# A change to a kernel

A Trainium2 kernel in raw Bass. Each change is traced through the code before it is run; then its result is given, and at the end why.

## The inputs

From the reference program:

~~~python
D_MODEL = 1024
BATCH = 1
SEQ = 512
DEPTH = 2
DEC_BATCH = 8
DEC_SEQ = 8
PAST_LEN = 1024
PAGE_SIZE = 128
HEAD_DIM = 64
N_HEADS_FOX = D_MODEL // (2 * HEAD_DIM)
N_HEADS_DIFF = D_MODEL // (4 * HEAD_DIM)
DIFF_VDIM = 2 * HEAD_DIM
FOX_WIDTH = N_HEADS_FOX * HEAD_DIM
DIFF_QK_WIDTH = N_HEADS_DIFF * 2 * HEAD_DIM
DIFF_V_WIDTH = N_HEADS_DIFF * DIFF_VDIM
L0_KV_WIDTH = FOX_WIDTH + DIFF_QK_WIDTH
N_HEADS_DSA = D_MODEL // HEAD_DIM
N_KV_DSA = N_HEADS_DSA // 4
IDX_HEADS = 4
IDX_DIM = 64
TOPK_MAX = 256
D_FF = ((8 * D_MODEL + 3 * 256 - 1) // (3 * 256)) * 256
ROPE_THETA = 10000.0
Q_BLOCK = 128
LAMBDA_INIT = 0.8 - 0.6 * math.exp(-0.3 * 0)
FORGET_BIAS_CENTER = 2.0
EPS = 1e-6
L0_WIDTHS = (FOX_WIDTH, FOX_WIDTH, FOX_WIDTH, N_HEADS_FOX, DIFF_QK_WIDTH, DIFF_QK_WIDTH, DIFF_V_WIDTH)
L1_WIDTHS = (N_HEADS_DSA * HEAD_DIM, N_KV_DSA * HEAD_DIM, N_KV_DSA * HEAD_DIM, IDX_HEADS * IDX_DIM, IDX_DIM, IDX_HEADS)
kernel_name = 'hybrid_fox_diff_dsa_step'
~~~

The reference program's inputs, by name, type and shape:

~~~text
x_prompt: float32 [1, 512, 1024]
x_sample: float32 [8, 8, 1024]
cache_l0_k: float32 [80, 128, 1024]
cache_l0_v: float32 [80, 128, 1024]
cache_l0_logf: float32 [80, 128, 8]
cache_l1_k: float32 [80, 128, 4, 64]
cache_l1_v: float32 [80, 128, 4, 64]
cache_l1_kidx: float32 [80, 128, 64]
page_table: int32 [8, 8]
attn_norm0: float32 [1024]
w_in0: float32 [1024, 3080]
b_f0: float32 [8]
qn_fox0: float32 [64]
kn_fox0: float32 [64]
qn_diff0: float32 [64]
kn_diff0: float32 [64]
lam_q1_0: float32 [64]
lam_k1_0: float32 [64]
lam_q2_0: float32 [64]
lam_k2_0: float32 [64]
subln0: float32 [128]
w_out0: float32 [1024, 1024]
ffn_norm0: float32 [1024]
w_gate0: float32 [1024, 2816]
w_up0: float32 [1024, 2816]
w_down0: float32 [2816, 1024]
attn_norm1: float32 [1024]
w_in1: float32 [1024, 1860]
qn_dsa1: float32 [64]
kn_dsa1: float32 [64]
w_out1: float32 [1024, 1024]
ffn_norm1: float32 [1024]
w_gate1: float32 [1024, 2816]
w_up1: float32 [1024, 2816]
w_down1: float32 [2816, 1024]
~~~

## The kernel

This version passes the check below. Parts that the changes do not touch are left out, as marked.

~~~python
from contextlib import ExitStack
import math
import numpy as np
import concourse.bass as bass
from concourse import mybir
P = 128
D_MODEL, SEQ, DEC_BATCH, DEC_SEQ = 1024, 512, 8, 8
PAST_LEN, PAGE_SIZE, HEAD_DIM = 1024, 128, 64
N_PAGES = PAST_LEN // PAGE_SIZE
SAMP = DEC_BATCH * DEC_SEQ
TOK = SEQ + SAMP
WIDE = TOK + SAMP
PT = SEQ // P
NT = PT + 1
KC = D_MODEL // P
D_FF = ((8 * D_MODEL + 3 * 256 - 1) // (3 * 256)) * 256
FC = D_FF // P
HALF = HEAD_DIM // 2
FOX = D_MODEL // (2 * HEAD_DIM)
DIFF = D_MODEL // (4 * HEAD_DIM)
HEADS = 16
KVH = 4
IDXH = 4
KEYS = PAST_LEN + DEC_SEQ
BANK = 512
# ... lines 26 to 28 left out
NEG = -1e30
TAKEN = -3e38
K_PROMPT, K_SAMPLE = min(256, SEQ // 4), min(256, KEYS // 4)
ALU = mybir.AluOpType
ACT = mybir.ActivationFunctionType
AX = mybir.AxisListType.X
# ... lines 35 to 42 left out
    shape = list(ap.shape)
# ... lines 44 to 46 left out
    cols, at = [], {}
# ... lines 48 to 51 left out
        at[name] = (sum(c.shape[1] for c in cols), a.shape[1])
# ... lines 53 to 83 left out
    def __init__(self, eng, sem, before=0):
        self.eng, self.sem, self.before, self.n = eng, sem, before, 0
    def ok(self, ins):
        self.n += 1
        return ins.then_inc(self.sem, 1)
    def wait(self):
        self.eng.wait_ge(self.sem, self.before + self.n)
# ... lines 91 to 95 left out
        self.K, self.tiles, self.issued, self.counts, self.landed = K, [], 0, [0, 0], []
# ... lines 97 to 123 left out
    def lo(self, dve, n, count_more=0):
# ... lines 125 to 164 left out
        self.nc, self.K, self.gain, self.rows_ready, self.banks = nc, K, gain, rows_ready, banks
        names = ("squared", "mean_ok", "rstd_ok", "scaled", "turned", "out_act", "out_dve", "gain_in")
        self.S = {x: K.sem(f"{tag}_{x}") for x in names}
# ... lines 168 to 209 left out
        for half in range(2):
# ... lines 211 to 220 left out
        for half in range(2):
# ... lines 222 to 226 left out
        for u, src, hi, _, _ in self.pieces(t):
# ... lines 228 to 230 left out
        for u, src, hi, lo, below in self.pieces(t):
# ... lines 232 to 236 left out
def load_and_norm(nc, K, gain, tag):
    rows_in = [K.sem(f"rows_landed_{t}") for t in range(NT)]
    const, small = K.sem("const_landed"), K.sem("small_landed")
    W = K.weights
# ... lines 241 to 316 left out
        self.p, self.t, self.rows = part, t, rows_of(t)
        self.norm = self.head = self.ready = self.copy = None
def project(nc, K, parts, tag, side=None):
    names = ("multiplied", "squared", "mean_ok", "rstd_ok", "gained", "psum_free", "roped", "scaled", "turned",
             "tables", "turned_out", "copied", "chain", "copies_stored", "passed", "lower_out", "whole")
    S = {n: K.sem(f"{tag}_{n}") for n in names}
    stored = [K.sem(f"{tag}_stored_{i}") for i in range(3)]
# ... lines 324 to 329 left out
        it = Item(p, t)
# ... lines 331 to 350 left out
    for it in info:
        it.store_before = None
# ... lines 353 to 356 left out
    W = K.weights
# ... lines 358 to 360 left out
        for n, _ in p.tiles[:-1]:
# ... lines 362 to 366 left out
        for n, _ in p.tiles[:-1] if t == 0 else p.tiles[-1:] if t == NT - 1 else ():
# ... lines 368 to 371 left out
    for i, it in enumerate(info):
# ... lines 373 to 376 left out
    with ExitStack() as mem:
# ... lines 378 to 451 left out
        def _(act):
            def turn_out(it):
# ... lines 454 to 456 left out
                for j, (_, dst, scale) in enumerate(todo):
                    src = K.ps[:, 6 + it.head % 2, j * P:j * P + n]
# ... lines 459 to 475 left out
            for b in range(len(parts)):
                now = info[b * NT:(b + 1) * NT]
# ... lines 478 to 539 left out
        def _(dve):
            s = Steps(dve, S["chain"])
# ... lines 542 to 603 left out
            def rotate(i, src):
# ... lines 605 to 621 left out
                if p.heads == 5 * HEAD_DIM:
                    for e in range(2):
                        at, other = (p.heads - HEAD_DIM + x * HALF for x in (e, 1 - e))
# ... lines 625 to 664 left out
class ForgetGates:
    CUTS = (0, 2 * P, TOK)
    def __init__(self, nc, K, mem, rows):
        self.nc, self.K, self.rows = nc, K, rows
# ... lines 669 to 671 left out
        self.S = {n: K.sem("gates_" + n) for n in names}
# ... lines 673 to 675 left out
        self.low, self.e = sb("low", [P, NT, FOX]), sb("e", [P, NT, FOX])
# ... lines 677 to 682 left out
        self.prod = sb("prod", [P, HEAD_DIM])
# ... lines 684 to 689 left out
    def place(self, a, b):
        self.by_gate = [x[0:FOX, 0:self.CUTS[h + 1] - self.CUTS[h]] for h, x in enumerate((a, b))]
    def tensor(self, pe, slot):
        K, S = self.K, self.S
# ... lines 694 to 704 left out
        if slot == 4:
            pe.wait_ge(S["copied"], 2)
            for t in range(NT):
                n, half = rows_of(t), int(t * P >= self.CUTS[1])
                at = t * P - self.CUTS[half]
# ... lines 710 to 728 left out
        K, S = self.K, self.S
# ... lines 730 to 744 left out
    def gpsimd(self, pool):
        K = self.K
        pool.indirect_dma_start(self.page_logf, None, K.cache_l0_logf.rearrange("n k h -> n (k h)"),
                                bass.IndirectOffsetOnAxis(ap=K.page_rows[:, 0:1], axis=0)).then_inc(self.S["pages_in"], 16)
# ... lines 749 to 753 left out
        K, S = self.K, self.S
        s = self.chain = Steps(dve, S["chain"])
# ... lines 756 to 764 left out
        for half in range(2):
            dve.wait_ge(S["multiplied"], half + 1)
            dve.tensor_copy(self.by_gate[half], self.BY_GATE[half]).then_inc(S["copied"], 1)
    def vector(self, dve, b, x):
        K, S, s = self.K, self.S, self.chain
# ... lines 770 to 795 left out
        if (b, x) == (2, 0):
# ... lines 797 to 801 left out
            s.wait()
            dve.tensor_copy(self.total[:, :], self.page_cum[:, :, PAGE_SIZE - 1]).then_inc(S["scanned"], 1)
        if (b, x) == (3, 0):
            dve.wait_ge(S["summed"], 2)
            s.ok(dve.tensor_copy(self.carry[SAMP:2 * SAMP, :], self.CARRY))
            s.wait()
# ... lines 808 to 812 left out
        if (b, x) == (3, 1):
# ... lines 814 to 816 left out
            s.wait()
# ... lines 818 to 821 left out
            s.wait()
    def sync(self, sp, i):
        K, S, scr = self.K, self.S, self.K.fox_rows
        if i == 4:
            sp.wait_ge(S["logf_ok"], 2)
            for t in range(NT):
                sp.dma_start(self.rows(t), K.logf[0:rows_of(t), t, :]).then_inc(S["stored"], 16)
# ... lines 829 to 836 left out
    def end_sync(self, sp):
        sp.wait_ge(self.S["stored"], 16 * NT)
        sp.wait_ge(self.S["scratch"], 16 * (1 + DEC_BATCH))
def prompt_attention(nc, K, tag, q_at, k_at, v_at, gates, mask, mixed, sample_top=None, early_keys=None, retired=(), prompt_top=None):
    names = ("scored", "shifted", "exped", "summed", "scaled", "blended", "turned_0", "turned_1", "out_0", "out_1",
             "weighed", "read_out", "finished", "chain")
    S = {n: K.sem(f"{tag}_{n}") for n in names}
    turned, out = (S["turned_0"], S["turned_1"]), (S["out_0"], S["out_1"])
    PAIRS = HEADS // 2
# ... lines 846 to 849 left out
    with ExitStack() as mem:
# ... lines 851 to 861 left out
        def _(pe):
            def scores(u):
# ... lines 864 to 892 left out
            def weigh(u):
# ... lines 894 to 905 left out
                for j in range(qt + 1):
                    for i in range(1 if mixed(p) else 2):
                        rows = slice(0, P) if mixed(p) else slice(i * HEAD_DIM, (i + 1) * HEAD_DIM)
# ... lines 909 to 923 left out
        def _(act):
# ... lines 925 to 943 left out
            def finish(u):
                p, qt = units[u]
                if qt == PT - 1:
                    act.wait_ge(S["weighed"], u + 1)
                    act.activation(K.att[:, p, 0:SEQ], O, ACT.Copy)\
                       .then_inc(S["finished"] if mixed(p) else S["read_out"], 1)
            for x in range(n + 3):
                if x < n:
                    exps(x)
                if 2 <= x < n + 2:
# ... lines 954 to 962 stand in the diff
                    if mixed(p):
                        pool.wait_ge(S["exped"], 2 * u + 1)
                        pool.wait_ge(S["summed"], u + 1)
                        pool.tensor_scalar(keys_of(u, 0), keys_of(u, 0), scale[:, 2 * u:2 * u + 1], None, ALU.mult)\
                            .then_inc(S["scaled"], 1)
        @block.vector
        def _(dve):
            s = Steps(dve, S["chain"])
            def top(u):
                dve.wait_ge(S["scored"], u + 1)
                a = 2 * (u % 2)
# ... lines 974 to 981 stand in the diff
                if mixed(units[u][0]):
                    dve.wait_ge(S["summed"], u + 1)
                    s.ok(dve.tensor_scalar(scale[:, 2 * u + 1:2 * u + 2], scale[:, 2 * u + 1:2 * u + 2],
                                           K.minus_lam[:, 0:1], None, ALU.mult))
            def blend(u):
                if mixed(units[u][0]):
                    dve.wait_ge(S["scaled"], n_mixed[u + 1])
                    s.wait()
                    dve.scalar_tensor_tensor(out=keys_of(u, 0), in0=keys_of(u, 1), scalar=scale[:, 2 * u + 1:2 * u + 2],
                                             in1=keys_of(u, 0), op0=ALU.mult, op1=ALU.add).then_inc(S["blended"], 1)
            def finish(u):
                p, qt = units[u]
                if not mixed(p) and qt == PT - 1:
                    dve.wait_ge(S["read_out"], n_plain[u + 1] // PT)
                    dve.wait_ge(S["weighed"], u + 1)
                    dve.tensor_tensor(K.att[:, p, 0:SEQ], K.att[:, p, 0:SEQ], R, ALU.mult).then_inc(S["finished"], 1)
# ... lines 998 to 1019 left out
class EarlyKeys:
    def __init__(self, nc, K, tag, cache_k, first_at):
        self.nc, self.K, self.cache_k = nc, K, cache_k
        self.k_in = [K.sem(f"{tag}_k_in_{j}") for j in range(N_PAGES)]
# ... lines 1024 to 1033 left out
class HeadNorm:
    def __init__(self, K, name, views, squares, sums, banks):
        self.K, self.views, self.squares, self.banks = K, views, squares, banks
        names = ("squared", "summed", "mean_ok", "rstd_ok", "spread", "normed")
        self.S = {x: K.sem(f"{name}_{x}") for x in names}
# ... lines 1039 to 1056 left out
    def mean(self, dve):
        dve.wait_ge(self.S["summed"], 1)
        dve.tensor_scalar(self.norm[:, 0, :], self.sums, 1.0 / P, EPS, ALU.mult, ALU.add).then_inc(self.S["mean_ok"], 1)
# ... lines 1060 to 1075 left out
    def apply(self, dve):
        for k in range(self.n):
# ... lines 1078 to 1081 left out
            dve.scalar_tensor_tensor(out=view, in0=view, scalar=self.K.subln_col8[:, 0:1], in1=scale,
                                     op0=ALU.mult, op1=ALU.mult).then_inc(self.S["normed"], 1)
    def done(self, eng):
        eng.wait_ge(self.S["normed"], self.n)
def sample_attention(nc, K, tag, cache_k, cache_v, new_v, row_bias, bias_sel, width, chunks, fill_q, new_k, new_mask,
# ... lines 1087 to 1090 left out
    S = {n: K.sem(f"{tag}_{n}") for n in names}
    k_in = [K.sem(f"{tag}_k_in_{j}") for j in range(N_PAGES)] if early is None else early.k_in
    v_in = [K.sem(f"{tag}_v_in_{j}") for j in range(N_PAGES)]
# ... lines 1094 to 1100 left out
    with ExitStack() as mem:
# ... lines 1102 to 1126 left out
        SC, NEWS, NEWT, O = K.ps[:, 2:4, :], K.ps[:, 4, 0:DEC_SEQ], K.ps[0:DEC_SEQ, 4, P:2 * P], K.ps[:, 7, 0:vw]
# ... lines 1128 to 1169 left out
        def _(pe):
# ... lines 1171 to 1188 left out
            def scores(b):
# ... lines 1190 to 1251 left out
        def kt_out(eng, i, b):
# ... lines 1253 to 1257 left out
            src = K.ps[:, i % 2, :].rearrange("p (c n) -> p c n", c=len(cs))
# ... lines 1259 to 1297 left out
        def _(dve):
            s0 = Steps(dve, S["chain"])
# ... lines 1300 to 1304 left out
            STEPS = 7 + (0 if coef is None else 1)
# ... lines 1306 to 1356 left out
                s = Steps(dve, S["chain"], b * STEPS + 1)
# ... lines 1358 to 1368 left out
            s = Steps(dve, S["chain"], LAST * STEPS + 1)
# ... lines 1370 to 1374 left out
def selected_attention(nc, K, cache_k, cache_v, new_v, fill_q, new_k, out, early):
# ... lines 1376 to 1378 left out
    S = {n: K.sem("s1_" + n) for n in names}
    k_in = [early.k_in, [K.sem(f"s1_k_in_1_{j}") for j in range(N_PAGES)]]
    v_in = [[K.sem(f"s1_v_in_{s}_{h}") for h in range(2)] for s in range(2)]
    WIDTH, CHUNKS, UNITS = 256, 2, N_PAGES // 2
    VW = WIDTH // 4
    rows4 = [slice(32 * i, 32 * i + 32) for i in range(4)]
    with ExitStack() as mem:
# ... lines 1386 to 1401 left out
        def news_of(b):
            at = VW + DEC_SEQ * (b % 2)
# ... lines 1404 to 1407 left out
        def _(sp):
# ... lines 1409 to 1424 left out
            now, later = ids(0), ids(1)
            load_k(1, later)
            load_v(0, now)
            for b in range(1, B):
                now = later
# ... lines 1430 to 1434 left out
        def _(pe):
# ... lines 1436 to 1450 left out
            def scores(b):
# ... lines 1452 to 1524 left out
        def kt_out(eng, b, i):
# ... lines 1526 to 1530 left out
            src = K.ps[:, i % 2, :].rearrange("p (c n) -> p c n", c=CHUNKS)
# ... lines 1532 to 1536 left out
        def _(act):
            def exp(b, x):
# ... lines 1539 to 1544 left out
                c0, c1, src = ((0, BANK, scores_of(b)[:, 0, :]), (BANK, PAST_LEN, scores_of(b)[:, 1, :]),
# ... lines 1546 to 1571 left out
        def _(dve):
            s = Steps(dve, S["chain"])
# ... lines 1574 to 1578 left out
            def shift(b):
                at = st[:, b % 2, :]
# ... lines 1581 to 1589 left out
            def sums(b):
                at = st[:, b % 2, :]
# ... lines 1592 to 1634 left out
def add_product(nc, K, tag, lhs_at, tiles, split=False, gain=None, store=None, subln=False):
    W = K.weights
# ... lines 1637 to 1641 left out
    for half in range(2):
        for tile, _ in tiles[half][:-1]:
# ... lines 1644 to 1648 left out
    with ExitStack() as mem:
# ... lines 1650 to 1666 left out
        def _(pe):
            for half in range(2):
                first, last = tiles[half][0][1][0], tiles[half][-1][1][-1]
                for tile, chunks in tiles[half]:
                    W.ready(pe, tile)
                    hi, lo = (x[:, 0:len(chunks) * BANK].rearrange("p (k n) -> p k n", n=BANK)
# ... lines 1673 to 1699 left out
        def _(act):
            if heads is not None:
                heads.square(act)
            if split:
                for c in range(KC):
                    act.activation(K.feat_hi[:, c, 0:SEQ], K.att[:, c, 0:SEQ], ACT.Copy).then_inc(hi_ok, 1)
                if heads is not None:
                    heads.done(act)
                act.activation(K.feat_hi[:, :, SEQ:TOK], K.att[:, :, SEQ:TOK], ACT.Copy).then_inc(hi_ok, 1)
# ... lines 1709 to 1728 left out
        def _(dve):
            if split:
                for c in range(KC):
                    dve.wait_ge(hi_ok, c + 1)
                    dve.tensor_tensor(K.feat_lo[:, c, 0:SEQ], K.att[:, c, 0:SEQ], K.feat_hi[:, c, 0:SEQ].bitcast(F32),
                                      ALU.subtract).then_inc(lo_ok, 1)
# ... lines 1735 to 1740 left out
                dve.tensor_tensor(K.feat_hi[:, :, TOK:WIDE], K.att[:, :, SEQ:TOK], K.feat_hi[:, :, SEQ:TOK].bitcast(F32),
                                  ALU.subtract).then_inc(lo_ok, 1)
            if late is not None:
                W.lo(dve, late)
            def add(item):
# ... lines 1746 to 1748 left out
                if t == PT:
                    dve.tensor_tensor(dst, dst, K.ps[0:SAMP, item % 8, :], ALU.add).then_inc(upper, 1)
                    dve.wait_ge(upper, half + 1)
                    dve.tensor_tensor(dst, dst, K.ps[SAMP:2 * SAMP, item % 8, :], ALU.add).then_inc(added, 1)
                else:
                    dve.tensor_tensor(dst, dst, K.ps[:, item % 8, :], ALU.add).then_inc(added, 1)
# ... lines 1755 to 1774 left out
def gate_up(nc, K, tag, act_hi, act_lo, first, n_chunks, pages=None):
    S = {n: K.sem(f"{tag}_{n}") for n in ("multiplied", "silu_ok", "up_ok", "hi_ok", "chunk_ok")}
    W = K.weights
    late = W.take_late()
    W.leave(first + n_chunks + 1)
    H = TOK // 2
# ... lines 1781 to 1784 left out
    with ExitStack() as mem:
        silu = mem.enter_context(nc.sbuf_tensor(f"{tag}_silu", [P, 2, 2, H], F32))
        prod = mem.enter_context(nc.sbuf_tensor(f"{tag}_prod", [P, 2, 2, H], F32))
# ... lines 1788 to 1794 left out
        def at(buf, n, stride, first, count):
# ... lines 1796 to 1808 left out
        def _(pe):
            def step(n, x, i):
                tile = first + x
                W.ready(pe, first, n)
                hi, lo = (v.rearrange("p (a k n) -> p a k n", a=2, k=KC) for v in W.parts_of(tile))
                pe.wait_ge(S["up_ok"], n + 1)
                for g in range(2):
                    for hf in range(2):
                        for k in range(KC):
                            cols = slice(hf * H, (hf + 1) * H)
                            ins = three_passes(pe, K.ps[:, 4 * x + 2 * g + hf, 0:H],
                                               (hi[:, g, k, :], lo[:, g, k, :]),
                                               (K.feat_hi[:, k, cols], K.feat_lo[:, k, cols]), k == 0, k == KC - 1)
                ins.then_inc(S["multiplied"], 1)
            every_chunk(pe, step)
        @block.scalar
        def _(act):
            def step(n, x, i):
                act.wait_ge(S["multiplied"], n + 1)
                act.wait_ge(S["up_ok"], n + 1)
                act.activation(silu[:, x, :, :], K.ps[:, 4 * x:4 * x + 2, 0:H], ACT.Silu).then_inc(S["silu_ok"], 1)
                if i is None:
                    if n < n_chunks - 1:
                        W.hi(act, first + n + 2)
                else:
                    W.hi(act, first + x + 2, i * 32)
                act.wait_ge(S["up_ok"], n + 3)
                act.activation(at(act_hi, n, WIDE, 0, TOK), flat(x), ACT.Copy).then_inc(S["hi_ok"], 1)
# ... lines 1837 to 1840 left out
        def _(dve):
            dve.sem_inc(S["up_ok"], 2)
            def step(n, x, i):
                dve.wait_ge(S["silu_ok"], n + 1)
                dve.wait_ge(S["chunk_ok"], n + 1)
                dve.tensor_tensor(prod[:, x, :, :], silu[:, x, :, :], K.ps[:, 4 * x + 2:4 * x + 4, 0:H], ALU.mult)\
                   .then_inc(S["up_ok"], 1)
                if i is None:
                    if n < n_chunks - 1:
                        W.lo(dve, first + n + 2)
                else:
                    W.lo(dve, first + x + 2, i * 2)
                dve.wait_ge(S["hi_ok"], n + 1)
                dve.wait_ge(S["up_ok"], n + 3)
                dve.tensor_tensor(at(act_hi, n, WIDE, TOK, SAMP), flat(x)[:, SEQ:TOK],
                                  at(act_hi, n, WIDE, SEQ, SAMP).bitcast(F32), ALU.subtract)
                dve.tensor_tensor(at(act_lo, n, SEQ, 0, SEQ), flat(x)[:, 0:SEQ],
                                  at(act_hi, n, WIDE, 0, SEQ).bitcast(F32), ALU.subtract).then_inc(S["chunk_ok"], 1)
            dve.sem_inc(S["chunk_ok"], 2)
            if late is not None:
                W.lo(dve, late)
            every_chunk(dve, step)
# ... lines 1863 to 1888 stand in the diff
        self.rows = mem.enter_context(nc.sbuf_tensor("kidx_pages", [P, DEC_BATCH, N_PAGES, HEAD_DIM], F32))
        self.landed = nc.alloc_semaphore(name="kidx_pages_landed")
    def load(self, sp, first, last):
        K = self.K
        for n in range(first, last):
            pid = sp.value_load(K.pages[0:1, n:n + 1], min_val=0, max_val=K.cache_l1_kidx.shape[0] - 1)
            sp.dma_start(self.rows[:, n // N_PAGES, n % N_PAGES, :], K.cache_l1_kidx[ds(pid, 1), :, :]
                         .rearrange("a k d -> (a k) d")).then_inc(self.landed, 16)
class PromptTop:
    ROUNDS = K_PROMPT // 8
    WITH_SCORES = 5
    def __init__(self, nc, K, mem):
        self.K = K
        self.prompt = mem.enter_context(nc.sbuf_tensor("select_prompt", [P, 3, SEQ], F32))
        self.best = mem.enter_context(nc.sbuf_tensor("select_best", [P, 3, 8], F32))
        self.views = [self.prompt[:, qt - 1, 0:(qt + 1) * P] for qt in range(1, PT)]
        self.chain, self.mask_ok = K.sem("select_chain"), K.sem("select_mask_ok")
# ... lines 1906 to 1908 left out
    def rounds(self, dve, count):
        s = self.s
        for _ in range(count):
            s.wait()
            for i, v in enumerate(self.views):
                s.ok(dve.max(self.best[:, i, :], v))
            s.wait()
# ... lines 1916 to 1918 left out
    def vector(self, dve, b, x):
        if b < 2 and x == NT:
            self.rounds(dve, 3)
        if b == 2 and x == NT:
            self.rounds(dve, 1)
            self.s.wait()
# ... lines 1925 to 1927 left out
    def masks(self, dve):
        K = self.K
        dve.tensor_copy(K.query_bf[:, :], K.c("query_sel")[0:DEC_SEQ, :])
        dve.tensor_copy(K.mask[:, 0, 0:P], K.c("causal")).then_inc(self.mask_ok, 1)
        for i, v in enumerate(self.views):
            to_mask(dve, K.mask[:, i + 1, 0:(i + 2) * P], v).then_inc(self.mask_ok, 1)
    def masks_ready(self, pe):
        pe.wait_ge(self.mask_ok, PT)
def score_keys(nc, K, top, sample_top, kidx_pages):
    names = ("kidx_turned", "kt_ok", "p_scored", "p_relu", "p_ok", "s_scored", "s_relu", "s_mixed", "chain",
             "weights_in", "weights_out", "q_ok", "mix_ok")
    S = {n: K.sem("scores_" + n) for n in names}
    GROUP = 4
    with ExitStack() as mem:
# ... lines 1942 to 1951 left out
        NEWS, NEWO = K.ps[:, 0, 0:DEC_SEQ], K.ps[0:32, 3, 0:DEC_SEQ]
        @block.sync
        def _(sp):
            sp.dma_start(K.idx_weights, K.wi[0:SAMP, PT, :]).then_inc(S["weights_out"], 16)
            sp.wait_ge(S["weights_out"], 16)
            by = K.idx_weights.rearrange("(g b q) h -> b h q g", g=2, b=GROUP)
            with nc.allow_non_contiguous_dma(reason="256 words"):
                for b in range(GROUP):
                    for h in range(IDXH):
                        at = 32 * b + DEC_SEQ * h
                        sp.dma_start(wt[at:at + DEC_SEQ, :], by[b, h]).then_inc(S["weights_in"], 16)
        @block.tensor
        def _(pe):
            for u, (qt, h) in enumerate(p_units):
                if u >= 4:
                    pe.wait_ge(S["p_relu"], u - 3)
                lo = (h % 2) * HEAD_DIM
# ... lines 1969 to 1978 left out
            def scores(g):
# ... lines 1980 to 1984 left out
                for j in range(N_PAGES):
                    lo = (j % 2) * HEAD_DIM
                    for x in range(GROUP):
                        b = GROUP * g + x
                        pe.matmul(K.ps[32 * x:32 * x + 32, 6 + j % 2, j // 2 * P:(j // 2 + 1) * P],
                                  qs[lo:lo + HEAD_DIM, b, :, :].rearrange("p h q -> p (h q)"),
                                  kt[lo:lo + HEAD_DIM, b, j // 2, :], start=True, stop=True)
                for x in range(GROUP):
                    b = GROUP * g + x
                    ins = pe.matmul(NEWS[32 * x:32 * x + 32, :], qs[0:HEAD_DIM, b, :, :].rearrange("p h q -> p (h q)"),
                                    K.ki[0:HEAD_DIM, SEQ + b * DEC_SEQ:SEQ + (b + 1) * DEC_SEQ], start=True, stop=True)
                ins.then_inc(S["s_scored"], 1)
            def mix_heads(g):
# ... lines 1998 to 2004 stand in the diff
                ins.then_inc(S["s_mixed"], 1)
            pe.wait_ge(kidx_pages.landed, 16 * N_PAGES * DEC_BATCH)
            for b in range(DEC_BATCH):
                turn(b)
                if b == GROUP + 1:
                    scores(0)
            mix_heads(0)
            scores(1)
            mix_heads(1)
        @block.scalar
        def _(act):
            def relus(g):
# ... lines 2017 to 2021 left out
                act.activation(srelu[:, PAST_LEN:KEYS], NEWS, ACT.Relu).then_inc(S["s_relu"], 1)
# ... lines 2023 to 2031 left out
                   .then_inc(S["kt_ok"], 1)
                if b == GROUP + 1:
                    relus(0)
            relus(1)
# ... lines 2036 to 2041 stand in the diff
                        "p c (b q) -> p b c q", b=DEC_BATCH)
                    dst = qs[half * HEAD_DIM:(half + 1) * HEAD_DIM, :, par:IDXH:2, :]
                    s.ok(dve.tensor_copy(dst, src))
            s.wait()
            dve.sem_inc(S["q_ok"], 1)
            for u, (qt, h) in enumerate(p_units):
                w = (qt + 1) * P
                dst, src, wh = top.prompt[:, qt - 1, 0:w], relu[:, u % 4, 0:w], K.wi[:, qt, h:h + 1]
                dve.wait_ge(S["p_relu"], u + 1)
                if h == 0:
                    dve.tensor_scalar(dst, src, wh, None, ALU.mult).then_inc(S["p_ok"], 1)
# ... lines 2053 to 2058 left out
            for qt in range(1, PT):
                at = top.prompt[:, qt - 1, qt * P:(qt + 1) * P]
                top.s.ok(dve.tensor_tensor(at, at, K.c("causal"), ALU.add))
            dve.wait_ge(S["weights_in"], 16 * GROUP * IDXH)
            for g in range(2):
                ins = dve.tensor_scalar(mix[:, g, :], K.c("idx_sel"), wt[:, g:g + 1], None, ALU.mult)
# ... lines 2065 to 2073 stand in the diff
            rows(1)
            s.wait()
            top.s.wait()
class Results:
    def __init__(self, K):
        self.K, self.done = K, K.sem("results_stored")
    def store(self, sp, t):
        K = self.K
        dst = K.y_prompt[0, t * P:(t + 1) * P, :] if t < PT else K.y_sample.rearrange("b t d -> (b t) d")
# ... lines 2083 to 2085 left out
def two_layers(nc, K):
    W = K.weights = Weights(K, lambda name: nc.alloc_semaphore(name=name))
# ... lines 2088 to 2107 left out
    def tok_rows(prompt, sample, c0, c1):
        def at(t):
# ... lines 2110 to 2127 left out
    with ExitStack() as layer:
        sb = lambda mem, name, shape: mem.enter_context(nc.sbuf_tensor(name, shape, F32))
        qs, ks = sb(layer, "qs0", [P, KC, SAMP]), sb(layer, "ks0", [P, KC, SAMP])
        K.logf = sb(layer, "logf", [P, NT, FOX])
        with ExitStack() as pr:
# ... lines 2133 to 2142 left out
            def v_part(name, c0):
                rows = tok_rows(K.p_l0_v, K.s_l0_v, c0, c0 + 512)
# ... lines 2145 to 2159 left out
            retired, K.phase_sems = K.phase_sems, []
            early = EarlyKeys(nc, K, "s0", K.cache_l0_k, None)
            prompt_attention(
                nc, K, "a0", q_at=lambda p, i, qt: qp[half_rows(i), p, qt * P:(qt + 1) * P],
                k_at=lambda p, i: kp[half_rows(i), p, :], v_at=values0, gates=True, mask=None,
                mixed=lambda p: p >= FOX // 2, early_keys=early, retired=retired)
            for h in retired:
                nc.release_semaphore(h)
        def fill_q0(dve, qz, b, ok):
            flat = qz[:, :, :].rearrange("p c n -> p (c n)")
            for half in range(2):
                rows = slice(half * HEAD_DIM, (half + 1) * HEAD_DIM)
# ... lines 2172 to 2175 left out
        def out0_fn(dve, OT, b):
            now = ds(b * DEC_SEQ + SEQ, DEC_SEQ)
            for x in range(2):
                o = OT[:, x, :].rearrange("p (i x a q) -> p i x a q", i=4, x=2, a=2)[:, :, x]
                for half in range(2):
                    rows = slice(half * HEAD_DIM, (half + 1) * HEAD_DIM)
# ... lines 2182 to 2190 left out
    kidx_pages = IndexPages(nc, K, second)
    ffn("f0", ffn0, next_gain=2, pages=kidx_pages)
    renew_semaphores(nc, K)
    with second as layer:
# ... lines 2195 to 2197 left out
        with ExitStack() as pr:
# ... lines 2199 to 2205 left out
            parts = [Part(l1["idx"], 324, 320, None, True,
# ... lines 2207 to 2210 left out
                          copies=[(slice(320, 324), lambda t: K.wi[0:rows_of(t), t, :], None, None,
                                   lambda dve, dst, src, s: dve.tensor_scalar(dst, src, SCALE * IDXH ** -0.5, None,
                                                                              ALU.mult))]),
                     Part(l1["kv"], 512, 256, 5, True,
                          stores=[(slice(0, 256), tok_rows(K.p_l1_k, K.s_l1_k, 0, 256))],
                          turns=[(plain(j), to(kp, ks, j), 1.0) for j in range(2)],
                          copies=[(slice(256, 512), lambda t: vp[:, t, :] if t < PT else vs[:, :],
                                   tok_rows(K.p_l1_v, K.s_l1_v, 0, 256), tok_rows(K.p_l1_v, K.s_l1_v, 0, 256), None)])]
            for g in range(2):
                parts.append(Part(l1[f"q{g}"], 512, 512, 4, True, paired=True,
                                  turns=[(plain(r), to(qp, qs, 4 * g + r), SCALE) for r in range(4)]))
# ... lines 2222 to 2227 stand in the diff
                nc, K, "a1", q_at=lambda p, i, qt: qp[half_rows(i), p, qt * P:(qt + 1) * P],
                k_at=lambda p, i: kp[half_rows(i), p // 4, :],
                v_at=lambda p, i, j: vp[:, j, (p // 4 * 2 + i) * HEAD_DIM:(p // 4 * 2 + i + 1) * HEAD_DIM],
                gates=False, mask=K.mask, mixed=lambda p: False, sample_top=sample_top, prompt_top=top, early_keys=early)
        def fill_q1(dve, qz, b, ok):
            for half in range(2):
                rows = slice(half * HEAD_DIM, (half + 1) * HEAD_DIM)
# ... lines 2235 to 2239 left out
        def out1_fn(dve, OT, b):
            o = OT[0:HEAD_DIM, 0, :].rearrange("p (g a r q) -> p g a r q", g=2, a=2, r=4)
            now = ds(b * DEC_SEQ + SEQ, DEC_SEQ)
# ... lines 2243 to 2259 left out
def renew_semaphores(nc, K):
    runs = number_runs(K.phase_sems)
    with nc.Block() as block:
        @block.gpsimd
        def _(pool):
            for lo, hi in runs:
                pool.sem_clear(range(lo, hi))
    for h in K.phase_sems:
        nc.release_semaphore(h)
    K.phase_sems = []
def build(nc, ins, outs, const_in):
    with ExitStack() as ctx:
        sb = lambda name, shape, dt=F32: ctx.enter_context(nc.sbuf_tensor(name, shape, dt))
        K = Kernel()
        K.x_prompt, K.x_sample, K.cache_l0_k = ins["x_prompt"], ins["x_sample"], ins["cache_l0_k"]
        K.cache_l0_v, K.cache_l0_logf, K.cache_l1_k = ins["cache_l0_v"], ins["cache_l0_logf"], ins["cache_l1_k"]
        K.cache_l1_v, K.cache_l1_kidx, K.page_table = ins["cache_l1_v"], ins["cache_l1_kidx"], ins["page_table"]
        K.b_f0, K.subln0, K.w_in0 = ins["b_f0"], ins["subln0"], ins["w_in0"]
        K.w_out0, K.w_gate0, K.w_up0 = ins["w_out0"], ins["w_gate0"], ins["w_up0"]
        K.w_down0, K.w_in1, K.w_out1 = ins["w_down0"], ins["w_in1"], ins["w_out1"]
        K.w_gate1, K.w_up1, K.w_down1 = ins["w_gate1"], ins["w_up1"], ins["w_down1"]
        flat = lambda x: x.rearrange("b t d -> (b t) d")
        heads_flat = lambda x: x.rearrange("b t g d -> (b t) (g d)")
        K.y_prompt, K.y_sample = outs["y_prompt"], outs["y_sample"]
        K.p_l0_k, K.p_l0_v, K.p_l0_logf = flat(outs["p_l0_k"]), flat(outs["p_l0_v"]), flat(outs["p_l0_logf"])
        K.p_l1_kidx, K.s_l0_k, K.s_l0_v = flat(outs["p_l1_kidx"]), flat(outs["s_l0_k"]), flat(outs["s_l0_v"])
        K.s_l0_logf, K.s_l1_kidx = flat(outs["s_l0_logf"]), flat(outs["s_l1_kidx"])
        K.p_l1_k, K.p_l1_v, K.s_l1_k = heads_flat(outs["p_l1_k"]), heads_flat(outs["p_l1_v"]), heads_flat(outs["s_l1_k"])
        K.s_l1_v = heads_flat(outs["s_l1_v"])
        K.phase_sems = []
        def sem(name):
            handle = nc.alloc_semaphore(name=name)
            K.phase_sems.append(handle)
            return handle
        K.sem = sem
        K.const_in = const_in
        K.head_gains = [ins[n] for n in ("qn_fox0", "kn_fox0", "qn_diff0", "kn_diff0", "qn_dsa1", "kn_dsa1")]
        K.norm_gains = [ins[n] for n in ("attn_norm0", "ffn_norm0", "attn_norm1", "ffn_norm1")]
        K.lam_vecs = [ins[n] for n in ("lam_q1_0", "lam_k1_0", "lam_q2_0", "lam_k2_0")]
        scratch = lambda name, shape: nc.dram_tensor(name, shape, F32, kind="Internal").ap()
        K.fox_rows = scratch("fox_rows", (DEC_BATCH, FOX, KEYS))
        K.mask_rows = nc.dram_tensor("mask_rows", (DEC_BATCH, DEC_SEQ, KEYS), BF16, kind="Internal").ap()
        K.idx_weights = scratch("idx_weights", (SAMP, IDXH))
        K.ps = ctx.enter_context(nc.psum_tensor("ps", [P, 8, BANK], F32))
        K.resid = sb("resid", [P, NT, D_MODEL])
        feat_hi_at = nc.sbuf_base
        K.feat_hi = sb("feat_hi", [P, KC, WIDE], F32R)
        feat_lo_at = nc.sbuf_base
# ... lines 2308 to 2314 stand in the diff
        K.w_hi, K.w_lo = sb("w_hi", [P, 2, Weights.SIZE], F32R), sb("w_lo", [P, 2, Weights.SIZE], F32R)
        K.const = sb("const", [P, const_in.shape[1]])
        K.ident_bf, K.causal_bf = sb("ident_bf", [P, P], BF16), sb("causal_bf", [P, P], BF16)
        K.c = lambda name: K.const[:, CONST_AT[name][0]:CONST_AT[name][0] + CONST_AT[name][1]]
        K.head_gain = sb("head_gain", [P, 6, HEAD_DIM])
        K.subln_col, K.subln_col8 = sb("subln_col", [P, 1]), sb("subln_col8", [P, 1])
        K.bias_f = sb("bias_f", [P, FOX])
        K.q_gain, K.q_column = sb("q_gain", [P, 1]), sb("q_column", [P, 1])
        K.w_gates = sb("w_gates", [P, KC, FOX])
        K.pages = sb("pages", [1, DEC_BATCH * N_PAGES], I32)
        K.page_rows = sb("page_rows", [DEC_BATCH * N_PAGES, 1], I32)
        K.lams = sb("lams", [P, 4, HEAD_DIM])
        K.lam, K.minus_lam, K.coef = sb("lam", [P, 1]), sb("minus_lam", [P, 1]), sb("coef", [P, 1])
# ... lines 2328 to 2350 left out
    for name, shape in _OUTS.items():
# ... lines 2352 to 2355 left out
~~~

## The check

Each version is built for the chip and then run in the instruction-level simulator with its race detector on. The run must end, and the outputs must be finite and agree with the reference within bounds. A version can fail by a data race, a semaphore race, a deadlock, NaN or inf, wrong values, a read of memory that it has not written, or a refusal by the build. The simulator fills memory that was never written with NaN and refuses most reads of bytes that still belong to an earlier tile.

## Change 1, to the kernel above

~~~diff
--- before.py
+++ after.py
@@ -954,9 +954,11 @@
                     turn_out(x - 2)
                 if x >= 3:
                     finish(x - 3)
-        if retired or any(mixed(p) for p in range(PAIRS)):
+        if sample_top is not None or retired or any(mixed(p) for p in range(PAIRS)):
             @block.gpsimd
             def _(pool):
+                if sample_top is not None:
+                    sample_top.gpsimd(pool)
                 for lo, hi in number_runs(retired):
                     pool.sem_clear(range(lo, hi))
                 for u, (p, _) in enumerate(units):
@@ -974,8 +976,8 @@
                 dve.tensor_reduce(minus[:, 2 * u:2 * u + 2], K.ps[:, a:a + 2, 0:width(u)], AX, ALU.max, negate=True)\
                    .then_inc(S["shifted"], 1)
                 if sample_top is not None:
-                    for i in range(SampleTop.HALVES * u // n, SampleTop.HALVES * (u + 1) // n):
-                        sample_top.half(dve, s, i)
+                    for i in range(SampleTop.STEPS * u // n, SampleTop.STEPS * (u + 1) // n):
+                        sample_top.step(dve, s, i)
             def sums(u):
                 dve.wait_ge(S["exped"], 2 * u + 2)
                 dve.reciprocal(scale[:, 2 * u:2 * u + 2], total[:, 2 * u:2 * u + 2]).then_inc(S["summed"], 1)
@@ -1863,26 +1865,105 @@
 def to_mask(dve, dst, view):
     return dve.tensor_scalar(dst, view, TAKEN * 0.5, NEG, ALU.is_gt, ALU.mult)
 class SampleTop:
-    HALVES = 2 * (K_SAMPLE // 8)
+    ROUNDS = K_SAMPLE // 8
+    HALVES = 2 * ROUNDS
+    STEPS = HALVES + 23
+    WIDTH = KEYS - BANK
+    LOWER, UPPER = slice(0, SAMP), slice(SAMP, 2 * SAMP)
+    PAD = -2e38
     def __init__(self, nc, K, mem):
         self.K = K
-        self.scores = mem.enter_context(nc.sbuf_tensor("sample_scores", [SAMP, KEYS], F32))
-        self.best = mem.enter_context(nc.sbuf_tensor("sample_best", [SAMP, 8], F32))
+        self.scores = mem.enter_context(nc.sbuf_tensor("sample_scores", [P, self.WIDTH], F32))
         self.mask = K.sample_mask
-        self.masked, self.stored = (K.sem("sample_" + n) for n in ("masked", "mask_stored"))
-    def half(self, dve, s, i):
-        s.wait()
-        if i % 2 == 0:
-            s.ok(dve.max(self.best[:, :], self.scores[:, :]))
+        self.best_ok, self.replaced, self.mirrored, self.kept, self.masked, self.stored = (
+            K.sem("sample_" + n) for n in ("best_ok", "replaced", "mirrored", "kept", "masked", "mask_stored"))
+    def place(self, free):
+        at = 0
+        def take(*shape):
+            nonlocal at
+            lo, at = at, at + math.prod(shape)
+            return free[:, lo:at].rearrange("p (a b) -> p a b", b=shape[1]) if len(shape) == 2 else free[:, lo:at]
+        self.all = take(self.WIDTH)
+        self.best, self.other, self.taken = (take(self.ROUNDS, 8) for _ in range(3))
+        self.count = take(4)
+        self.ranks = [take(BANK + self.WIDTH) for _ in range(2)]
+    def gpsimd(self, pool):
+        pool.tensor_copy(self.all[:, :], self.scores[:, :]).then_inc(self.kept, 1)
+        for x in self.ranks:
+            pool.memset(x[:, 0:BANK], 0.0).then_inc(self.kept, 1)
+        pool.wait_ge(self.kept, 3)
+        for r in range(self.ROUNDS):
+            back = self.ROUNDS - 1 - r
+            pool.wait_ge(self.best_ok, r + 1)
+            pool.tensor_copy(self.other[self.LOWER, back, :], self.best[self.UPPER, r, :]).then_inc(self.mirrored, 1)
+            pool.wait_ge(self.mirrored, 2 * r + 1)
+            pool.tensor_copy(self.other[self.UPPER, back, :], self.best[self.LOWER, r, :]).then_inc(self.mirrored, 1)
+            pool.wait_ge(self.mirrored, 2 * r + 2)
+    def step(self, dve, s, i):
+        r, n = i // 2, i - self.HALVES
+        lists = lambda x: x.rearrange("p r k -> p (r k)")
+        share, last, above, left = (self.count[:, c:c + 1] for c in range(4))
+        if n < 0 and i % 2 == 0:
+            if r:
+                dve.wait_ge(self.replaced, r)
+            dve.max(self.best[:, r, :], self.scores[:, :]).then_inc(self.best_ok, 1)
+        elif n < 0:
+            if r == 0:
+                dve.wait_ge(self.kept, 3)
+            dve.wait_ge(self.best_ok, r + 1)
+            dve.match_replace(self.scores[:, :], self.best[:, r, :], self.scores[:, :], TAKEN).then_inc(self.replaced, 1)
+        elif n < 4:
+            if n == 0:
+                dve.wait_ge(self.best_ok, self.ROUNDS)
+                dve.wait_ge(self.mirrored, 2 * self.ROUNDS)
+            for k in (2 * n, 2 * n + 1):
+                for half, op in ((self.LOWER, ALU.is_ge), (self.UPPER, ALU.is_gt)):
+                    s.ok(dve.tensor_tensor(self.taken[half, :, k], self.best[half, :, k], self.other[half, :, 7 - k], op))
+        elif n == 4:
+            s.wait()
+            s.ok(dve.tensor_reduce(share, lists(self.taken), AX, ALU.add))
+        elif n == 5:
+            s.wait()
+            s.ok(dve.tensor_scalar(self.taken[:, :, :], self.taken[:, :, :], -3e38, 3e38, ALU.mult, ALU.add))
+        elif n == 6:
+            s.wait()
+            s.ok(dve.tensor_tensor(self.taken[:, :, :], self.taken[:, :, :], self.best[:, :, :], ALU.add))
+        elif n == 7:
+            s.wait()
+            s.ok(dve.tensor_reduce(last, lists(self.taken), AX, ALU.min))
+        elif n == 8:
+            s.wait()
+            s.ok(dve.tensor_scalar(self.other[:, :, :], self.best[:, :, :], last, None, ALU.is_gt))
+            s.ok(dve.tensor_scalar(self.ranks[0][:, BANK:], self.all[:, :], last, None, ALU.is_equal))
+        elif n < 19:
+            s.wait()
+            if n == 9:
+                s.ok(dve.tensor_reduce(above, lists(self.other), AX, ALU.add))
+            if n == 10:
+                s.ok(dve.tensor_tensor(left, share, above, ALU.subtract))
+            src, dst = self.ranks[(n - 9) % 2], self.ranks[(n - 8) % 2]
+            back = 1 << n - 9
+            s.ok(dve.tensor_tensor(dst[:, BANK:], src[:, BANK:], src[:, BANK - back:BANK - back + self.WIDTH], ALU.add))
+        elif n == 19:
+            s.wait()
+            s.ok(dve.tensor_scalar(self.ranks[1][:, BANK:], self.ranks[0][:, BANK:], left, None, ALU.is_gt))
+        elif n == 20:
+            s.wait()
+            s.ok(dve.scalar_tensor_tensor(out=self.ranks[0][:, BANK:], in0=self.all[:, :], scalar=last,
+                                          in1=self.ranks[1][:, BANK:], op0=ALU.is_le, op1=ALU.mult))
+        elif n == 21:
+            s.wait()
+            s.ok(dve.scalar_tensor_tensor(out=self.ranks[1][:, BANK:], in0=self.all[:, :], scalar=last,
+                                          in1=self.ranks[0][:, BANK:], op0=ALU.is_lt, op1=ALU.max))
         else:
-            s.ok(dve.match_replace(self.scores[:, :], self.best[:, :], self.scores[:, :], TAKEN))
-        if i == self.HALVES - 1:
             s.wait()
-            to_mask(dve, self.mask[:, :], self.scores[:, :]).then_inc(self.masked, 1)
+            dve.tensor_scalar(self.mask[:, :], self.ranks[1][:, BANK:], NEG, None, ALU.mult).then_inc(self.masked, 1)
     def store(self, sp):
         sp.wait_ge(self.masked, 1)
-        sp.dma_start(self.K.mask_rows.rearrange("b q k -> (b q) k"), self.mask[:, :]).then_inc(self.stored, 16)
-        sp.wait_ge(self.stored, 16)
+        rows = self.K.mask_rows.rearrange("b q k -> (b q) k")
+        sp.dma_start(rows[:, 0:BANK], self.mask[self.LOWER, 0:BANK]).then_inc(self.stored, 16)
+        sp.dma_start(rows[:, BANK:KEYS], self.mask[self.UPPER, :]).then_inc(self.stored, 16)
+        sp.wait_ge(self.stored, 32)
 class IndexPages:
     def __init__(self, nc, K, mem):
         self.K = K
@@ -1998,7 +2079,7 @@
                 pe.wait_ge(S["s_relu"], 2 * g + 2)
                 pe.wait_ge(S["mix_ok"], 1)
                 if g:
-                    pe.wait_ge(S["chain"], 4 + 2)
+                    pe.wait_ge(S["chain"], 5 + 3)
                 for dst, lo, hi in ((K.ps[0:32, 1, :], 0, BANK), (K.ps[0:32, 2, :], BANK, PAST_LEN),
                                     (NEWO, PAST_LEN, KEYS)):
                     ins = pe.matmul(dst, mix[:, g, :], srelu[:, lo:hi], start=True, stop=True)
@@ -2036,6 +2117,7 @@
         @block.vector
         def _(dve):
             s = Steps(dve, S["chain"])
+            s.ok(dve.memset(sample_top.scores[SampleTop.LOWER, BANK:], SampleTop.PAD))
             for half in range(2):
                 for par in range(2):
                     src = K.qi[par * HEAD_DIM:(par + 1) * HEAD_DIM, :, SEQ:TOK].rearrange(
@@ -2065,9 +2147,10 @@
             ins.then_inc(S["mix_ok"], 1)
             def rows(g):
                 dve.wait_ge(S["s_mixed"], g + 1)
-                now = slice(32 * g, 32 * g + 32)
-                s.ok(dve.tensor_copy(sample_top.scores[now, 0:PAST_LEN].rearrange("p (g k) -> p g k", g=2), K.ps[0:32, 1:3, :]))
-                s.ok(dve.tensor_tensor(sample_top.scores[now, PAST_LEN:KEYS], NEWO, K.c("new_mask")[0:32, :], ALU.add))
+                low, high = (slice(half + 32 * g, half + 32 * g + 32) for half in (0, SAMP))
+                s.ok(dve.tensor_copy(sample_top.scores[low, 0:BANK], K.ps[0:32, 1, :]))
+                s.ok(dve.tensor_copy(sample_top.scores[high, 0:BANK], K.ps[0:32, 2, :]))
+                s.ok(dve.tensor_tensor(sample_top.scores[high, BANK:], NEWO, K.c("new_mask")[0:32, :], ALU.add))
             top.rounds(dve, 3)
             rows(0)
             top.rounds(dve, top.WITH_SCORES - 3)
@@ -2222,6 +2305,7 @@
             sample_top, top = SampleTop(nc, K, pr), PromptTop(nc, K, pr)
             project(nc, K, parts[:1], "pi")
             score_keys(nc, K, top, sample_top, kidx_pages)
+            sample_top.place(kidx_pages.rows.rearrange("p b a d -> p (b a d)"))
             project(nc, K, parts[1:], "p1", side=top)
             early = EarlyKeys(nc, K, "s1", K.cache_l1_k.rearrange("n k g d -> n k (g d)"), 2 * BANK)
             prompt_attention(
@@ -2308,7 +2392,7 @@
         K.feat_lo = sb("feat_lo", [P, KC, TOK], F32R)
         K.att = nc.alloc_sbuf_tensor_at("att", [P, KC, TOK], F32, offset=feat_lo_at)
         K.mask = nc.alloc_sbuf_tensor_at("mask", [P, PT, SEQ], BF16, offset=feat_hi_at)
-        K.sample_mask = nc.alloc_sbuf_tensor_at("sample_mask", [SAMP, KEYS], BF16, offset=feat_hi_at + 4 * SEQ * 2)
+        K.sample_mask = nc.alloc_sbuf_tensor_at("sample_mask", [P, KEYS - BANK], BF16, offset=feat_hi_at + 4 * SEQ * 2)
         K.query_bf = nc.alloc_sbuf_tensor_at("query_bf", [DEC_SEQ, P], BF16, offset=feat_hi_at + 16 * SEQ * 2)
         K.kt0 = nc.alloc_sbuf_tensor_at("kt0", [P, 2 * Weights.SIZE], F32, offset=feat_hi_at)
         K.w_raw = sb("w_raw", [P, 2, Weights.SIZE])
~~~

### Trace

1. Hunks in order.
- `prompt_attention`: the gpsimd block also opens when `sample_top` is given, and calls `sample_top.gpsimd(pool)` first.
- `top(u)`: spreads `STEPS` instead of `HALVES` over the units and calls `step`.
- `SampleTop`: scores become [128, 520]; four new semaphores; `place` carves views; new `gpsimd`, `step` and two-part `store`.
- `mix_heads`: chain wait 6 becomes 8.
- `score_keys` vector: a memset of `scores[0:64, 512:]` joins the chain.
- `rows(g)`: three writes instead of two, from banks 1, 2, 3.
- `place` is called on `kidx_pages.rows`.
- `sample_mask` becomes [128, 520] BF16.

2. Constants. KEYS = 1032 and WIDTH = 520. K_SAMPLE = min(256, 258) = 256, so ROUNDS = 32, HALVES = 64 and STEPS = 87, with n running 0 to 22. Units number 8 pairs × 4 = 32. Trip u=0 runs step 0 and 1 (87//32 = 2); u=16 starts at 43; u=31 runs 84 to 86. All 87 steps run once, and the final `else` is n=22.

3. Does the `place` area fit? `rows` is [P, 8, 8, 64], 4096 words per partition. The takes are 520 + 3·256 + 4 + 2·1032 = 3356 words. It fits. Its earlier readers are the `turn` transposes in `score_keys`, a finished block, and the page DMAs are awaited by `pe.wait_ge(kidx_pages.landed, 16 * N_PAGES * DEC_BATCH)`. The tensor belongs to `second`, still open as `layer`. No old reader remains.

4. Is every score word written under the new shape? Partitions 0–63: columns 0–511 by `low` (32g to 32g+31) from bank 1, columns 512–519 by the memset with -2e38. Partitions 64–127: columns 0–511 from bank 2 and 512–519 from NEWO plus mask. g=0 and g=1 cover both 32-row groups. All 128×520 words have a writer, and the regions are disjoint.

5. Chain count: memset 1, q copies 2×2 = 4, rows(0) 3, total 8 = `5 + 3`. PE's second mix overwrites banks 1, 2, 3 only after all three reads. PromptTop uses `top.s`, a different semaphore. The wait cannot be met early, since eight is exactly the sum of everything issued up to rows(0), and rows(1) needs the second mix.

6. Pool prologue. The copy of `scores` into `all` and two memsets of `ranks[x][:, 0:512]` raise `kept` to 3. Could DVE destroy scores before Pool has copied them? `dve.max` only reads; the first `match_replace` does `dve.wait_ge(self.kept, 3)`. That line closes it, and also orders the later reads of the zero pads.

7. Rounds. r=0: max writes `best[:,0]`, best_ok 1; replace waits 1, replaced 1. r=1: max waits replaced 1. r=31: max waits 31; replace waits best_ok 32. In place read-after-write is therefore semaphored, as the Trainium skill's VectorE page requires for dependent DVE operations. Pool waits best_ok r+1, and `best[:,r]` is never rewritten, so DVE running ahead does no harm. All best_ok increments come from one engine, each later max standing behind the previous replace.

8. Pool mirroring moves partitions 64–127 to 0–63 and back. r=0 writes `other[:,31]`, r=31 writes `other[:,0]`. Consecutive copies are separated by `mirrored` 2r+1 and 2r+2; each reads DVE's `best`, not the preceding Pool output. The starts 64 and 0 are aligned, and all operands are SBUF, so the rule against PSUM on GpSimd is not touched. DVE waits `mirrored` ≥ 64 before reading `other`. Deadlock? Pool depends only on max operations; DVE depends on kept and mirrored in that direction, with no return edge beyond best_ok already issued.

9. Merge arithmetic. Position j = 8r+k faces `other[half, r, 7-k]`, which is partner block 31-r, entry 7-k, rank 255-j. Element j of a sorted list is in the union's top 256 exactly when it beats partner rank 255-j; ties go to the lower keys through `is_ge`/`is_gt`. Correct. Four steps cover k = 0..7.

10. Threshold. Taken 1 gives -3e38+3e38 = 0, then plus best is exact; taken 0 gives about 3e38, finite under 3.4e38 for small scores, and below it when best is -1e30. The minimum is the last taken value. With no taken elements `last` is about 3e38, share and above are 0, and everything is dropped, which is right. Otherwise `left = share - above` is the number of ties kept, counts up to 256 being exact.

11. Scan. n=9: src ranks[0], back 1, slice 511:1031. n=13: back 16, slice 496:1016. n=18: src ranks[1], dst ranks[0], back 512, slice 0:520. Ten doublings cover 520 columns. The result lies in ranks[0], and n=19 reads ranks[0]. `above` is written at n=9 and read at n=10 after `s.wait()`; `left` is written there and read at n=19. The final flag is 1 for values below `last` or ties past `left`, times NEG. Values above `last` stay 0. This agrees with the old mask's meaning.

12. Could a later write meet an outstanding earlier read on DVE? `taken` is rewritten at n=5 after the n=4 read, `other` at n=8 after n<4; each starts with `s.wait()` over all counted operations. The final operation also waits.

13. Mask and store. The mask covers bytes 4096 to 5136 of the `feat_hi` area; `K.mask` ends at 4 · 512 · 2 = 4096 and `query_bf` starts at 16384. The newly used upper partitions at 4096 could meet the early key buffer; the EarlyKeys lines that place it (1024–1033) are left out. Store copies 512 lower and 520 upper columns, two increments, wait 32; disjoint DRAM columns together make 1032.

14. The newly entered `number_runs(retired)` gets an empty tuple in layer 1; its lines are left out, and nothing printed shows it failing. Four more semaphores are added in the second phase; the total cannot be formed. Comparison inputs and pointer scalars share a start partition, so the different-quadrant rule is not met.

15. Weighing. No printed access lacks an order, and the selection reproduces exact top-256 with ties to the earlier key. The riskiest new access is DVE's in-place replacement of scores against Pool's copy, closed by `dve.wait_ge(self.kept, 3)`. The residue is unseen lines: the early key placement and the empty run list. The forecast is a pass.

Verdict before the run: it passes the check (chance of passing: 82 in 100).

### Result

The version passed the check. It also gave the right result on a Trainium2 chip.

## Why change 1 passed

A near version failed with a data race:

~~~text
RaceCondition: Serialization hazard (Pool instruction with Q7 core 4 reading SBUF partitions 64-79 then Pool instruction with Q7 core 0 reading SBUF partitions 64-79): the earlier instruction is Pool instruction #89 and engine Pool is only synchronized with Pool instructions through #88 when the current instruction issues; two Q7 cores both reading, or both writing, the same 16 SBUF partitions at the same time can corrupt data and hang the Pool engine (seen on trn2 hardware). Make the Pool engine wait for the earlier instruction's completion before it issues the current one.
Earlier instruction:
[cut]
~~~

From that version to this one:

~~~diff
--- before.py
+++ after.py
@@ -1892,4 +1892,5 @@
         for x in self.ranks:
             pool.memset(x[:, 0:BANK], 0.0).then_inc(self.kept, 1)
+        pool.wait_ge(self.kept, 3)
         for r in range(self.ROUNDS):
             back = self.ROUNDS - 1 - r
~~~

The place most easily broken is the hand-over inside the Pool queue in `gpsimd`. `pool.tensor_copy(self.all[:, :], self.scores[:, :])` starts at partition 0, so Q7 core 4 reads partitions 64-79. The first mirrored copy reads `self.best[self.UPPER, r, :]`, whose operand starts at partition 64, so core 0 reads 64-79. The message states the rule: two cores reading the same 16 partitions at once can corrupt data and hang the Pool engine. The Trainium skill's GPSIMD page adds that consecutive Pool instructions are no barrier between the cores.

`pool.wait_ge(self.kept, 3)` keeps it right: the copy and both memsets must complete before the loop issues. `pool.wait_ge(self.best_ok, r + 1)` cannot replace it at `r` = 0, because the first `dve.max` does not depend on `kept`. DVE's own wait on `kept`, before the first `match_replace`, holds back DVE and not Pool.

The near version lacks only that Pool line. Its message reports core 4 and then core 0 on partitions 64-79, with instruction #89 not synchronized. The message as cut does not name the lines; the pair is likely the `self.all` copy and the first mirrored copy. Within the loop the `mirrored` waits separate each copy from the next.

The trace in hindsight. The forecast was right. Steps 6 to 8 carried it, since they traced the `kept`, `best_ok` and `mirrored` counts, and the other counts hold on recount: 3356 of 4096 words in step 3, a chain of 8 in step 5, the merge of step 9 and the ten doublings of step 11. The gap is in step 6, which credits `kept` only to DVE's wait, and in step 15, which names that wait as the riskiest point; the Pool queue's own wait between the full copy and the first mirrored copy was never examined. Steps 13 and 14 rested on left-out lines for the early key placement and the empty run list; the pass settles both for this version.

To carry over. When a Pool instruction that reads (or writes) all 128 partitions is followed by one that also reads (or also writes) through an operand starting at another partition, check that Pool itself waits for the first to complete, because the cores then reach the same 16 partitions under different numbers. A wait on another engine does not by itself supply that.
